# A change to a kernel

A Trainium2 kernel in raw Bass for eight cores. Each change is traced through the code before it is run; then its result is given, and at the end why.

## The inputs

From the reference program:

~~~python
D_MODEL = 1024
BATCH = 2
SEQ = 16384
DEPTH = 1
DEC_BATCH = 32
DEC_SEQ = 32
PAST_LEN = 2048
D_MIX = D_MODEL
W_A = D_MIX // 2
W_B = D_MIX - W_A
CONV_W = 3
HIST_C = CONV_W - 1
POOL_WINDOWS = (2, 4, 8, 16)
N_GROUPS_B = len(POOL_WINDOWS)
GC = W_B // N_GROUPS_B
HIST_P = max(POOL_WINDOWS) - 1
PLE_DIM = 256
PROJ_W = 4 * W_A + 2 * W_B
EPS = 1e-6
def setup_inputs(seed: int = 0) -> dict:
    key = jax.random.key(seed)
    ks = jax.random.split(key, 20)
    f32 = jnp.float32
    nrm = lambda k, shape, s: jax.random.normal(k, shape, f32) * s
    return {
        "x_prompt": nrm(ks[0], (BATCH, SEQ, D_MODEL), 1.0),
        "x_sample": nrm(ks[1], (DEC_BATCH, DEC_SEQ, D_MODEL), 1.0),
        "cache_conv": nrm(ks[2], (DEPTH, DEC_BATCH, HIST_C, W_A), 1.0),
        "cache_pool": nrm(ks[3], (DEPTH, DEC_BATCH, HIST_P, W_B), 1.0),
        "p_prompt": nrm(ks[4], (DEPTH, BATCH, SEQ, PLE_DIM), 1.0),
        "p_sample": nrm(ks[5], (DEPTH, DEC_BATCH, DEC_SEQ, PLE_DIM), 1.0),
        "g_mix": 1.0 + nrm(ks[6], (DEPTH, D_MODEL), 0.05),
        "w_in": nrm(ks[7], (DEPTH, D_MODEL, PROJ_W), D_MODEL ** -0.5),
        "conv_w": nrm(ks[8], (DEPTH, CONV_W, W_A), CONV_W ** -0.5),
        "conv_b": nrm(ks[9], (DEPTH, W_A), 0.02),
        "pool_w": nrm(ks[10], (DEPTH, N_GROUPS_B, GC, GC), GC ** -0.5),
        "pool_scale": 1.0 + nrm(ks[11], (DEPTH, W_B), 0.1),
        "w_out": nrm(ks[12], (DEPTH, D_MIX, D_MODEL), D_MIX ** -0.5),
        "g_ple": 1.0 + nrm(ks[13], (DEPTH, D_MODEL), 0.05),
        "w_ple_gate": nrm(ks[14], (DEPTH, D_MODEL, D_MODEL), D_MODEL ** -0.5),
        "w_ple": nrm(ks[15], (DEPTH, PLE_DIM, D_MODEL), PLE_DIM ** -0.5),
        "g_final": 1.0 + nrm(ks[16], (D_MODEL,), 0.05),
    }
~~~

## The kernel

This version passes the check below. Parts that the changes do not touch are left out, as marked.

~~~python
import numpy as np
from contextlib import ExitStack
import concourse.bass as bass
import concourse.mybir as mybir
from concourse.bass_utils import run_bass_kernel_spmd
F32 = mybir.dt.float32
BF16 = mybir.dt.bfloat16
AF = mybir.ActivationFunctionType
ALU = mybir.AluOpType
D = 1024
PLE = 256
EPS = 1e-6
HALO = 16
NCORES = 8
def build(NPS):
    NT = NPS + 1
    SPOS = NPS
    NPTOK = NPS * 512
    NQ = 4 * NPS + 1
    NXN, NXO = 4, 4
    nc = bass.Bass("TRN2", target_bir_lowering=False)
    def din(name, shape):
        return nc.dram_tensor(name, shape, F32, kind="ExternalInput").ap()
    def dout(name, shape):
        return nc.dram_tensor(name, shape, F32, kind="ExternalOutput").ap()
# ... lines 26 to 35 left out
    pool_w = din("pool_w", [4, 128, 128])
    prm_in = din("prm", [128, 36])
    gfin_in = din("gfin", [128, D])
    icnt_in = din("icnt", [128, 4, 16])
    ident_in = nc.dram_tensor("ident", [128, 128], BF16, kind="ExternalInput").ap()
    yp = dout("yp", [NPTOK, D])
    ys = dout("ys", [128, D])
    sconv_p = dout("sconv_p", [128, 4, 2])
    spool_p = dout("spool_p", [128, 4, 15])
    sconv_s = dout("sconv_s", [128, 4, 4, 2])
    spool_s = dout("spool_s", [128, 4, 4, 15])
    es = ExitStack()
    with es:
        def sb(name, shape, dt):
            return es.enter_context(nc.sbuf_tensor(name, shape, dt))
        def psum(name, shape, dt):
            return es.enter_context(nc.psum_tensor(name, shape, dt))
        def sem(name):
            return es.enter_context(nc.semaphore(name))
        xn = sb("xn", [128, NXN, D], F32)
        xo = sb("xo", [128, NXO, D], F32)
        pin = sb("pin", [128, 2, 512], F32)
        winA = sb("winA", [128, 4, 8, 512], BF16)
        winB = sb("winB", [128, 4, 8, 256], BF16)
        woutb = sb("woutb", [128, 8, D], BF16)
        wgb = sb("wgb", [128, 8, D], BF16)
        wpb = sb("wpb", [128, 2, D], BF16)
        pwb = sb("pwb", [128, 4, 128], BF16)
        prm = sb("prm_sb", [128, 36], F32)
        gfin = sb("gfin_sb", [128, D], F32)
        icnt = sb("icnt_sb", [128, 4, 16], F32)
        idb = sb("idb", [128, 128], BF16)
        nh = sb("nh", [128, 1], F32)
        hn = [sb(f"hn{i}", [128, D], BF16) for i in range(2)]
        hb = sb("hb", [128, D], BF16)
        hnT = [sb(f"hnT{i}", [128, 8, 512], BF16) for i in range(2)]
        hnTh = sb("hnTh", [128, 8, HALO], BF16)
        yT = [sb(f"yT{i}", [128, 8, 512], BF16) for i in range(2)]
        hbT = sb("hbT", [128, 8, 128], BF16)
        pT = [sb(f"pT{i}", [128, 2, 512], BF16) for i in range(2)]
        th = sb("th0", [128, D], F32)
        UP = [sb(f"UP{c}", [128, 1, 2 + 512], F32) for c in range(4)]
        VP = [sb(f"VP{g}", [128, 1, 16 + 512], F32) for g in range(4)]
        US = [sb(f"US{c}", [128, 4, 2 + 32], F32) for c in range(4)]
        VS = [sb(f"VS{g}", [128, 4, 16 + 32], F32) for g in range(4)]
        tA2 = sb("tA2", [128, 512], F32)
        tA3 = sb("tA3", [128, 512], F32)
        tB1 = sb("tB1", [128, 512], F32)
        sA = sb("sA", [128, 16 + 512], F32)
        sB = sb("sB", [128, 16 + 512], F32)
        tB3 = sb("tB3", [128, 512], BF16)
        t16 = sb("t16", [128, 16], F32)
        t16h = sb("t16h", [128, 16], F32)
        st1 = sb("st1", [128, NQ], F32)
        st2 = sb("st2", [128, NQ], F32)
        st3 = sb("st3", [128, NQ], F32)
        sth = sb("sth", [128, 1], F32)
        TR = psum("TR", [128, 1024], BF16)
        NB = 7
        PB = [psum(f"PB{i}", [128, 512], F32) for i in range(NB)]
        d_xn = [sem(f"d_xn{i}") for i in range(NXN)]
        d_xo = [sem(f"d_xo{i}") for i in range(NXO)]
        d_y = [sem(f"d_y{i}") for i in range(NXO)]
        d_p, d_prm, d_idb, d_halo, d_cache = sem("d_p"), sem("d_prm"), sem("d_idb"), sem("d_halo"), sem("d_cache")
        d_gfin, d_icnt = sem("d_gfin"), sem("d_icnt")
        d_statep, d_states = sem("d_statep"), sem("d_states")
        pe_a, pe_b, pe_m = sem("pe_projA"), sem("pe_projB"), sem("pe_poolmm")
        pe_hA, pe_hB = sem("pe_haloA"), sem("pe_haloB")
        pe_th, pe_tn, pe_to = sem("pe_trhalo"), sem("pe_trN"), sem("pe_trO")
        pe_w, pe_g, pe_p = sem("pe_wout"), sem("pe_gate"), sem("pe_ple")
        a_hsq, a_hhn, a_hh, a_hv = sem("a_halosq"), sem("a_halohn"), sem("a_haloh"), sem("a_halov")
        a_u, a_z, a_c, a_v, a_zb = sem("a_u"), sem("a_siluA"), sem("a_conv0"), sem("a_v"), sem("a_siluB")
        a_sq1, a_hn1, a_sq2, a_hb = sem("a_sq1"), sem("a_hn1"), sem("a_sq2"), sem("a_hb")
        a_sq3, a_th = sem("a_sq3"), sem("a_tanh")
        v_hst, v_hT, v_hu, v_hn = sem("v_halost"), sem("v_haloT"), sem("v_halou"), sem("v_hn1")
        a_warm = sem("a_warm")
        v_u, v_c1, v_c2, v_y = sem("v_u"), sem("v_conv1"), sem("v_conv2"), sem("v_bconv")
        v_s, v_t16, v_pl, v_m = sem("v_sum"), sem("v_t16"), sem("v_pooled"), sem("v_mixB")
        v_s1, v_s2, v_s3 = sem("v_st1"), sem("v_st2"), sem("v_st3")
        v_nT, v_oT = sem("v_hnT"), sem("v_hbT")
        v_add, v_gp, v_fin = sem("v_add"), sem("v_gateple"), sem("v_fin")
        g_nh, g_hpw, g_pT = sem("g_nh"), sem("g_halopow"), sem("g_pT")
        g_ya, g_uh, g_vh, g_s = sem("g_ya"), sem("g_uhist"), sem("g_vhist"), sem("g_sum")
        g_p1, g_p2, g_p3, g_add = sem("g_pow1"), sem("g_pow2"), sem("g_pow3"), sem("g_add")
        def is_s(i):
            return i == SPOS
        def nsub(i):
            return 1 if is_s(i) else 4
        def ntok(i):
            return 128 if is_s(i) else 512
        def dims(i):
            return (4, 32) if is_s(i) else (1, 512)
        q0 = [sum(nsub(t) for t in range(i)) for i in range(NT + 1)]
        tile_of = [i for i in range(NT) for j in range(nsub(i))]
        prompts = [i for i in range(NT) if not is_s(i)]
        FIRST, LAST = prompts[0], prompts[-1]
        def rows_of(q):
            i = tile_of[q]
            return None if is_s(i) else prompts.index(i) * 512 + (q - q0[i]) * 128
        def prompts_before(i):
            return len([t for t in prompts if t < i])
        NU = 4 * NT
        w_at, tr_at = {}, {}
        for i in range(NT):
            for j in range(nsub(i)):
                w_at[4 * (i + 1) + j] = q0[i] + j
                if i >= 1:
                    tr_at[4 * (i - 1) + j] = q0[i] + j
        g_at = {n + 1: q for n, q in w_at.items()}
        NALL = max(g_at) + 1
        norm_at = {}
        for n, q in tr_at.items():
            norm_at.setdefault(n if n < 4 else n - 1, []).append(q)
        def gof(n):
            return 3 - n % 4
        def gp_done(q):
            return 2 * q + 2
        def cw(jj, c):
            col = 16 + jj * 4 + c
            return prm[:, col:col + 1]
        def cbias(c):
            return prm[:, 28 + c:29 + c]
        def pscale(g):
            return prm[:, 32 + g:33 + g]
        yT1f = yT[1][:].bitcast(F32).rearrange("p k n -> p (k n)")
        stg_views = [yT1f[:, 0:1024], yT1f[:, 1024:2048], th[:, :], gfin[:, :],
                     pin[:, :, :].rearrange("p k t -> p (k t)")] + [xo[:, s, :] for s in range(NXO)]
        NV = len(stg_views)
        V_YT, V_TH, V_GFIN, V_PIN, V_XO = (0, 1), 2, 3, 4, 5
        d_stg = [sem(f"d_stg{i}") for i in range(NV)]
        s_stg = [sem(f"s_stg{i}") for i in range(NV)]
        first = [("in", 0, s) for s in range(6)] + [("pool", 0)]
        first += [("in", c, s) for c in range(1, 4) for s in range(6)] + [("out", k) for k in range(8)]
        rest = [("gate", k) for k in range(8)] + [("ple", k) for k in range(2)]
        rest_views = [V_XO + 1, V_XO + 2, V_XO + 3, V_GFIN]
        stages = first + rest
        view_of = {w: n % NV for n, w in enumerate(first)}
        view_of.update({w: rest_views[n % 4] for n, w in enumerate(rest)})
        use_no = {}
        STG_USES = [0] * NV
# ... lines 176 to 178 left out
        def stage_src(w):
            if w[0] == "in":
                return w_in[6 * w[1] + w[2]]
            if w[0] == "out":
                return w_out[w[1] * 128:(w[1] + 1) * 128, :]
            if w[0] == "gate":
                return w_gate[w[1] * 128:(w[1] + 1) * 128, :]
            if w[0] == "ple":
                return w_ple[w[1] * 128:(w[1] + 1) * 128, :]
            return pool_w.rearrange("g c d -> c g d")
        def stage_view(w):
            v = stg_views[view_of[w]]
            if w[0] == "pool":
                return v[:, 0:512].rearrange("p (g n) -> p g n", g=4)
            return v
        def in_parts(w):
            c, st = w[1], w[2]
            v = stage_view(w)
            if st < 4:
                return [(2 * st + r, v[:, r * 512:(r + 1) * 512], winA[:, c, 2 * st + r, :]) for r in range(2)]
            return [(4 * (st - 4) + r, v[:, r * 256:(r + 1) * 256], winB[:, c, 4 * (st - 4) + r, :]) for r in range(4)]
        def wait_landed(e, w):
            e.wait_ge(d_stg[view_of[w]], 16 * use_no[w])
        def wait_converted(e, w):
            e.wait_ge(s_stg[view_of[w]], use_no[w])
        def consumed(w):
            return s_stg[view_of[w]]
        bank_no, bank_free = {}, []
        tr_no, tr_free = {}, []
        def use_bank(name, free):
            bank_no[name] = len(bank_free)
            bank_free.append(free)
        def use_tr(name, free):
            tr_no[name] = len(tr_free)
            tr_free.append(free)
# ... lines 214 to 216 left out
        for n in range(NALL):
            c = n % 4
            if n < NU:
                use_bank(("A", n, 0), (a_u, n + 1))
                use_bank(("A", n, 1), (v_u, n + 1))
                if n == 0:
                    use_bank(("A", n, 2), (a_z, n + 1))
                    use_bank(("A", n, 3), (v_y, n + 1))
                if n < 4:
                    use_bank(("hA", n, 0), (a_hh, c + 1))
                    use_bank(("hA", n, 1), (v_hu, c + 1))
                if n >= 4 and n in tr_at:
                    use_tr(("N", tr_at[n]), (v_nT, tr_at[n] + 1))
            if n == NU:
                use_bank(("M", n - 1), (v_m, n))
            if n in g_at:
                q = g_at[n]
                for hf in range(2):
                    use_bank(("G", q, hf), (a_th, 2 * q + hf + 1))
                for hf in range(2):
                    use_bank(("P", q, hf), (v_gp, 2 * q + hf + 1))
            if n < NU:
                if n >= 1:
                    use_bank(("M", n - 1), (v_m, n))
                    use_bank(("A", n, 2), (a_z, n + 1))
                    use_bank(("A", n, 3), (v_y, n + 1))
            if n in w_at:
                q = w_at[n]
                for hf in range(2):
                    use_bank(("W", q, hf), (v_add, 2 * q + hf + 1))
            if n < NU:
                if n < 4:
                    use_bank(("hB", n), (a_hv, c + 1))
                use_bank(("B", n, 0), (a_v, n + 1))
                use_bank(("B", n, 1), (a_zb, n + 1))
                if n < 4 and n in tr_at:
                    use_tr(("N", tr_at[n]), (v_nT, tr_at[n] + 1))
            if n in w_at:
                use_tr(("O", w_at[n]), (v_oT, w_at[n] + 1))
        def bank(*name):
            return PB[bank_no[name] % NB]
        def U_of(i, c):
            return US[c] if is_s(i) else UP[c]
        def V_of(i, g):
            return VS[g] if is_s(i) else VP[g]
        def v3(ap, i):
            return ap.rearrange("p (s t) -> p s t", s=dims(i)[0])
        def sv(buf, i):
            S_, T_ = dims(i)
            return buf[:, 0:S_ * (16 + T_)].rearrange("p (s t) -> p s t", s=S_)
        def sums(i, g):
            S_, T_ = dims(i)
            V, a3, b3 = V_of(i, g), sv(sA, i), sv(sB, i)
            W = 2 ** (g + 1)
            lo = 16 - (W - 2)
            steps = [(a3[:, :, lo:16 + T_], V[:, :, lo:16 + T_], V[:, :, lo - 1:15 + T_])]
            src, dst, sh = a3, b3, 2
            while 2 * sh <= W:
                lo = 16 - (W - 2 * sh)
                steps.append((dst[:, :, lo:16 + T_], src[:, :, lo:16 + T_], src[:, :, lo - sh:16 + T_ - sh]))
                src, dst, sh = dst, src, 2 * sh
            return steps, src
        def g_sums_before(n):
            return 7 * (n // 4) + (0, 4, 7, 7)[n % 4]
        def v_sums_before(n):
            return 3 * (n // 4) + (0, 0, 0, 2)[n % 4]
        def tensor_program(e):
            def take(*name):
                n = bank_no[name]
                if n >= NB:
                    e.wait_ge(*bank_free[n - NB])
                return PB[n % NB]
            def take_tr(*name):
                n = tr_no[name]
                if n >= 1:
                    e.wait_ge(*tr_free[n - 1])
            def proj(dst, wts, c, r, src, n, done):
                for k in range(8):
                    mm = e.matmul(dst[:, 0:n], lhsT=wts[:, c, k, r * 128:(r + 1) * 128], rhs=src[:, k, 0:n],
                                  start=(k == 0), stop=(k == 7))
                mm.then_inc(done, 1)
            def proj_as_landed(n):
                T, src = ntok(0), hnT[0]
                dst = [take("A", n, r) for r in range(4)]
                for k in range(8):
                    if k % 2 == 0:
                        wait_converted(e, ("in", 0, k // 2))
                    for r in range(4):
                        mm = e.matmul(dst[r][:, 0:T], lhsT=winA[:, 0, k, r * 128:(r + 1) * 128], rhs=src[:, k, 0:T],
                                      start=(k == 0), stop=(k == 7))
                        if k == 7:
                            mm.then_inc(pe_a, 1)
            def transposes(src, k0, k1, rows):
                for k in range(k0, k1):
                    t = e.transpose(out=TR[:, k * 128:k * 128 + rows], in_=src[0:rows, k * 128:(k + 1) * 128],
                                    identity=idb[0:rows, 0:rows])
                return t
            def n_transposes(q):
                if q < 4:
                    e.wait_ge(v_hn, q + 1)
                else:
                    e.wait_ge(a_hn1, q - 3)
                take_tr("N", q)
                transposes(hn[q % 2], 0, 8, 128).then_inc(pe_tn, 1)
            def o_transposes(q):
                take_tr("O", q)
                e.wait_ge(a_hb, 2 * q + 1)
                transposes(hb, 0, 4, 128)
                e.wait_ge(a_hb, 2 * q + 2)
                transposes(hb, 4, 8, 128).then_inc(pe_to, 1)
            def pool_mm(n):
                T = ntok(n // 4)
                e.wait_ge(v_pl, n + 1)
                b = take("M", n)
                if n == 0:
                    wait_converted(e, ("pool", 0))
                e.matmul(b[:, 0:T], lhsT=pwb[:, gof(n), :], rhs=tB3[:, 0:T], start=True, stop=True).then_inc(pe_m, 1)
            def wout(q):
                i = tile_of[q]
                j = q - q0[i]
                e.wait_ge(g_ya, 4 * i + 4)
                e.wait_ge(v_m, 4 * i + 4)
                if q == 0:
# ... lines 340 to 347 left out
            def gate(q):
                e.wait_ge(v_oT, q + 1)
                if q == 0:
                    for k in range(8):
                        wait_converted(e, ("gate", k))
                for hf in range(2):
                    b = take("G", q, hf)
                    for k in range(8):
                        mm = e.matmul(b[:, :], lhsT=hbT[:, k, :], rhs=wgb[:, k, hf * 512:(hf + 1) * 512],
                                      start=(k == 0), stop=(k == 7))
                    mm.then_inc(pe_g, 1)
# ... lines 359 to 377 left out
            for n in range(NALL):
                i, c = n // 4, n % 4
                if n < NU:
                    T = ntok(i)
# ... lines 382 to 392 left out
                    if n < 4:
                        e.wait_ge(v_hT, 1)
                        for r in range(2):
                            proj(take("hA", n, r), winA, c, r, hnTh, HALO, pe_hA)
                    if n >= 4 and n in tr_at:
                        n_transposes(tr_at[n])
                if n == NU:
                    pool_mm(n - 1)
                if n in g_at:
                    gate(g_at[n])
                    ple(g_at[n])
                if n < NU:
                    if n >= 1:
                        pool_mm(n - 1)
                        for r in (2, 3):
                            proj(take("A", n, r), winA, c, r, src, T, pe_a)
                if n in w_at:
                    wout(w_at[n])
                if n < NU:
                    if n < 4:
                        wait_converted(e, ("in", c, 4))
# ... lines 414 to 416 left out
                    proj(take("B", n, 1), winB, c, 1, src, T, pe_b)
                    if n < 4 and n in tr_at:
                        n_transposes(tr_at[n])
                if n in w_at:
                    o_transposes(w_at[n])
        def scalar_program(e):
            def square1(q):
                e.wait_ge(d_xn[q % NXN], 16 * (q // NXN + 1))
                if q < 4:
                    junk = woutb[:, q, :]
                else:
                    junk = hn[q % 2][:, :]
                    e.wait_ge(pe_tn, q - 1)
                    e.wait_ge(pe_th, 1)
                e.activation(out=junk, in_=xn[:, q % NXN, :], func=AF.Square,
                             accum_out=st1[:, q:q + 1]).then_inc(a_sq1, 1)
            def scale1(q):
                e.wait_ge(g_p1, q + 1)
                e.activation(out=hn[q % 2][:, :], in_=xn[:, q % NXN, :], func=AF.Copy,
                             scale=st1[:, q:q + 1]).then_inc(a_hn1, 1)
            def cast_h(q):
                if q >= 1:
                    e.wait_ge(pe_to, q)
                for hf in range(2):
                    e.wait_ge(v_add, 2 * q + hf + 1)
                    e.activation(out=hb[:, hf * 512:(hf + 1) * 512], in_=xo[:, q % NXO, hf * 512:(hf + 1) * 512],
                                 func=AF.Copy).then_inc(a_hb, 1)
            def square2(q):
                if q == 0:
                    e.wait_ge(s_stg[V_TH], STG_USES[V_TH])
                else:
                    e.wait_ge(a_sq3, q)
                e.activation(out=th[:, :], in_=xo[:, q % NXO, :], func=AF.Square,
                             accum_out=st2[:, q:q + 1]).then_inc(a_sq2, 1)
            def tanh(q):
                e.wait_ge(g_p2, q + 1)
                for hf in range(2):
                    e.wait_ge(pe_g, 2 * q + hf + 1)
                    e.activation(out=th[:, hf * 512:(hf + 1) * 512], in_=bank("G", q, hf)[:, :], func=AF.Tanh,
                                 scale=st2[:, q:q + 1]).then_inc(a_th, 1)
            def square3(q):
                e.wait_ge(g_add, q + 1)
                e.activation(out=th[:, :], in_=xo[:, q % NXO, :], func=AF.Square,
                             accum_out=st3[:, q:q + 1]).then_inc(a_sq3, 1)
            def u_copy(n):
                i, c = n // 4, n % 4
                T, T_ = ntok(i), dims(i)[1]
                if is_s(i):
                    e.wait_ge(d_cache, 16 * 8)
                elif i != FIRST:
                    e.wait_ge(g_uh, 4 * (prompts_before(i) - 1) + c + 1)
                e.wait_ge(pe_a, 4 * n + 1)
                e.activation(out=U_of(i, c)[:, :, 2:2 + T_], in_=v3(bank("A", n, 0)[:, 0:T], i),
                             func=AF.Copy).then_inc(a_u, 1)
            def conv0(n):
                i, c = n // 4, n % 4
                T, T_ = ntok(i), dims(i)[1]
                e.wait_ge(g_ya, n)
                e.wait_ge(v_u, n + 1)
                e.activation(out=v3(tA3[:, 0:T], i), in_=U_of(i, c)[:, :, 0:T_], func=AF.Identity, scale=cw(0, c),
                             bias=cbias(c)).then_inc(a_c, 1)
            def silu_a(n):
                T = ntok(n // 4)
                e.wait_ge(pe_a, 4 * n + 3)
                e.activation(out=tA2[:, 0:T], in_=bank("A", n, 2)[:, 0:T], func=AF.Silu).then_inc(a_z, 1)
            def v_copy(n):
                i, g = n // 4, gof(n)
                T, T_ = ntok(i), dims(i)[1]
                if is_s(i):
                    e.wait_ge(d_cache, 16 * 8)
                elif i != FIRST:
                    e.wait_ge(g_vh, 4 * (prompts_before(i) - 1) + n % 4 + 1)
                e.wait_ge(pe_b, 2 * n + 1)
                e.activation(out=V_of(i, g)[:, :, 16:16 + T_], in_=v3(bank("B", n, 0)[:, 0:T], i),
                             func=AF.Copy).then_inc(a_v, 1)
            def silu_b(n):
                T = ntok(n // 4)
                e.wait_ge(v_m, n)
                e.wait_ge(pe_b, 2 * n + 2)
                e.activation(out=tB1[:, 0:T], in_=bank("B", n, 1)[:, 0:T], func=AF.Silu).then_inc(a_zb, 1)
            def convert(w, out, **scaled):
                wait_landed(e, w)
                e.activation(out=out, in_=stage_view(w), func=AF.Copy, **scaled).then_inc(consumed(w), 1)
            def convert_in(w):
                wait_landed(e, w)
                parts = in_parts(w)
                for k, view, out in parts:
                    a = e.activation(out=out, in_=view, func=AF.Copy, scale=prm[:, k:k + 1])
                    if k == parts[-1][0]:
                        a.then_inc(consumed(w), 1)
# ... lines 507 to 522 left out
            for n in range(NALL):
                i, c = n // 4, n % 4
                if n < NU:
                    u_copy(n)
                    if n < 4:
# ... lines 528 to 535 left out
                for q in norm_at.get(n, []):
                    square1(q)
                if n < NU:
                    silu_a(n)
                for q in norm_at.get(n, []):
# ... lines 541 to 547 left out
                if n in w_at:
                    cast_h(w_at[n])
                if n < NU:
                    if n < 4:
                        e.wait_ge(pe_hB, c + 1)
                        e.activation(out=VP[gof(n)][:, 0, 0:16], in_=bank("hB", n)[:, 0:HALO],
                                     func=AF.Copy).then_inc(a_hv, 1)
                    v_copy(n)
                if n == 4:
                    convert(("gate", 3), wgb[:, 3, :], scale=prm[:, 11:12])
                if n in w_at:
                    square2(w_at[n])
                if n < NU:
                    silu_b(n)
                if n < 3:
# ... lines 563 to 566 left out
        def vector_program(e):
            def stat1(q):
                e.wait_ge(a_sq1, q + 1)
                e.tensor_scalar(out=st1[:, q:q + 1], in0=st1[:, q:q + 1], scalar1=1.0 / D, scalar2=EPS, op0=ALU.mult,
                                op1=ALU.add).then_inc(v_s1, 1)
            def stat2(q):
                e.wait_ge(a_sq2, q + 1)
                e.tensor_scalar(out=st2[:, q:q + 1], in0=st2[:, q:q + 1], scalar1=4.0 / D, scalar2=4.0 * EPS,
                                op0=ALU.mult, op1=ALU.add).then_inc(v_s2, 1)
            def stat3(q):
                e.wait_ge(a_sq3, q + 1)
                e.tensor_scalar(out=st3[:, q:q + 1], in0=st3[:, q:q + 1], scalar1=1.0 / D, scalar2=EPS, op0=ALU.mult,
                                op1=ALU.add).then_inc(v_s3, 1)
            def copy_hnT(q):
                i = tile_of[q]
                j = q - q0[i]
                e.wait_ge(pe_tn, q + 1)
                e.tensor_copy(out=hnT[i % 2][:, :, j * 128:(j + 1) * 128],
                              in_=TR[:, :].rearrange("p (k t) -> p k t", k=8)).then_inc(v_nT, 1)
            def copy_hbT(q):
                e.wait_ge(pe_to, q + 1)
                if q >= 1:
                    e.wait_ge(pe_g, 2 * q)
                e.tensor_copy(out=hbT[:], in_=TR[:, :].rearrange("p (k t) -> p k t", k=8)).then_inc(v_oT, 1)
            def add_out(q):
                e.wait_ge(d_xo[q % NXO], 16 * (q // NXO + 1))
                for hf in range(2):
                    x = xo[:, q % NXO, hf * 512:(hf + 1) * 512]
                    e.wait_ge(pe_w, 2 * q + hf + 1)
                    e.tensor_tensor(out=x, in0=bank("W", q, hf)[:, :], in1=x, op=ALU.add).then_inc(v_add, 1)
            def gate_ple(q):
                for hf in range(2):
                    t = th[:, hf * 512:(hf + 1) * 512]
                    e.wait_ge(a_th, 2 * q + hf + 1)
                    e.wait_ge(pe_p, 2 * q + hf + 1)
                    e.scalar_tensor_tensor(out=t, in0=t, scalar=1.0, in1=bank("P", q, hf)[:, :], op0=ALU.add,
                                           op1=ALU.mult).then_inc(v_gp, 1)
            def final(q):
                x = xo[:, q % NXO, :]
                if q == 0:
                    e.wait_ge(d_gfin, 16)
                e.wait_ge(g_p3, q + 1)
                e.scalar_tensor_tensor(out=x, in0=x, scalar=st3[:, q:q + 1], in1=gfin[:], op0=ALU.mult,
                                       op1=ALU.mult).then_inc(v_fin, 1)
            def halo_u(n):
                c = n % 4
                e.wait_ge(a_hh, c + 1)
                e.wait_ge(pe_hA, 2 * c + 2)
                e.tensor_tensor(out=UP[c][:, 0, 0:2], in0=bank("hA", n, 1)[:, HALO - 2:HALO],
                                in1=t16h[:, HALO - 2:HALO], op=ALU.mult).then_inc(v_hu, 1)
            def u_mul(n):
                i, c = n // 4, n % 4
                T, T_ = ntok(i), dims(i)[1]
                U = U_of(i, c)
                e.wait_ge(a_u, n + 1)
                e.wait_ge(pe_a, 4 * n + 2)
                e.tensor_tensor(out=U[:, :, 2:2 + T_], in0=v3(bank("A", n, 1)[:, 0:T], i),
                                in1=U[:, :, 2:2 + T_], op=ALU.mult).then_inc(v_u, 1)
            def taps(n):
                i, c = n // 4, n % 4
                T, T_ = ntok(i), dims(i)[1]
                U, t3 = U_of(i, c), v3(tA3[:, 0:T], i)
                e.wait_ge(a_c, n + 1)
                e.scalar_tensor_tensor(out=t3, in0=U[:, :, 1:1 + T_], scalar=cw(1, c), in1=t3, op0=ALU.mult,
                                       op1=ALU.add).then_inc(v_c1, 1)
                e.wait_ge(v_c1, n + 1)
                e.scalar_tensor_tensor(out=t3, in0=U[:, :, 2:2 + T_], scalar=cw(2, c), in1=t3, op0=ALU.mult,
                                       op1=ALU.add).then_inc(v_c2, 1)
            def b_mul(n):
                T = ntok(n // 4)
                e.wait_ge(v_c2, n + 1)
                e.wait_ge(pe_a, 4 * n + 4)
                e.tensor_tensor(out=tA3[:, 0:T], in0=bank("A", n, 3)[:, 0:T], in1=tA3[:, 0:T],
                                op=ALU.mult).then_inc(v_y, 1)
            def window_sum(n):
                i, g = n // 4, gof(n)
                e.wait_ge(a_v, n + 1)
                for s, (out, in0, in1) in enumerate(sums(i, g)[0]):
                    if s > 0:
                        e.wait_ge(v_s, v_sums_before(n) + s)
                    e.tensor_tensor(out=out, in0=in0, in1=in1, op=ALU.add).then_inc(v_s, 1)
            def pooled(n):
                i, g = n // 4, gof(n)
                T, T_ = ntok(i), dims(i)[1]
                V, fin = V_of(i, g), sums(i, g)[1]
                W = 2 ** (g + 1)
                if g < 2:
                    e.wait_ge(v_s, v_sums_before(n) + g + 1)
                else:
                    e.wait_ge(g_s, g_sums_before(n) + g + 1)
                e.wait_ge(pe_m, n)
                p = e.scalar_tensor_tensor(out=v3(tB3[:, 0:T], i), in0=fin[:, :, 16:16 + T_], scalar=1.0 / W,
                                           in1=V[:, :, 16:16 + T_], op0=ALU.mult, op1=ALU.subtract)
                if i == FIRST:
                    e.wait_ge(d_icnt, 16)
                    p.then_inc(v_t16, 1)
                    e.tensor_tensor(out=t16[:], in0=fin[:, 0, 16:32], in1=icnt[:, g, :],
                                    op=ALU.mult).then_inc(v_t16, 1)
                    e.wait_ge(v_t16, 2 * (n - 4 * FIRST) + 2)
                    p = e.tensor_tensor(out=tB3[:, 0:16], in0=t16[:], in1=V[:, 0, 16:32], op=ALU.subtract)
                p.then_inc(v_pl, 1)
            def mix_b(n):
                i, g = n // 4, gof(n)
                T = ntok(i)
                if n == 4:
                    e.wait_ge(s_stg[0], STG_USES[0])
                    e.wait_ge(s_stg[1], STG_USES[1])
                e.wait_ge(a_zb, n + 1)
                e.wait_ge(pe_m, n + 1)
                e.scalar_tensor_tensor(out=yT[i % 2][:, 4 + g, 0:T], in0=bank("M", n)[:, 0:T],
                                       scalar=pscale(g), in1=tB1[:, 0:T], op0=ALU.mult, op1=ALU.mult).then_inc(v_m, 1)
            def convert_in(w):
                wait_landed(e, w)
                parts = in_parts(w)
                for k, view, out in parts:
                    t = e.tensor_scalar(out=out, in0=view, scalar1=prm[:, k:k + 1], scalar2=None, op0=ALU.mult)
                    if k == parts[-1][0]:
                        t.then_inc(consumed(w), 1)
            def convert(w, out, scalar1):
                wait_landed(e, w)
                e.tensor_scalar(out=out, in0=stage_view(w), scalar1=scalar1, scalar2=None,
                                op0=ALU.mult).then_inc(consumed(w), 1)
            def scale1(q):
                e.wait_ge(g_p1, q + 1)
                if q >= 2:
                    e.wait_ge(pe_tn, q - 1)
                e.tensor_scalar(out=hn[q % 2][:, :], in0=xn[:, q % NXN, :], scalar1=st1[:, q:q + 1], scalar2=None,
                                op0=ALU.mult).then_inc(v_hn, 1)
            stat1(0)
            stat1(1)
            scale1(0)
            stat1(2)
            scale1(1)
            copy_hnT(0)
            stat1(3)
            scale1(2)
            copy_hnT(1)
            scale1(3)
            copy_hnT(2)
            e.wait_ge(d_prm, 16)
            convert_in(("in", 0, 0))
            copy_hnT(3)
            e.wait_ge(a_hsq, 1)
            e.tensor_scalar(out=sth[0:HALO, :], in0=sth[0:HALO, :], scalar1=1.0 / D, scalar2=EPS, op0=ALU.mult,
                            op1=ALU.add).then_inc(v_hst, 1)
            convert_in(("in", 0, 2))
            e.wait_ge(pe_th, 1)
            e.tensor_copy(out=hnTh[:], in_=TR[:, :].rearrange("p (k t) -> p k t", k=8)[:, :, 0:HALO]).then_inc(v_hT, 1)
            convert_in(("in", 0, 4))
            for n in range(NALL):
                i, c = n // 4, n % 4
                if n - 1 in w_at:
                    copy_hbT(w_at[n - 1])
                    stat2(w_at[n - 1])
                if n == 5:
                    for k in (0, 1):
                        convert(("ple", k), wpb[:, k, :], 0.5)
                if n < NU:
                    if n < 4:
                        halo_u(n)
                    u_mul(n)
                if 1 <= n <= NU:
                    pooled(n - 1)
                if n < NU:
                    if n >= 4 and n in tr_at:
                        copy_hnT(tr_at[n])
                    if n < 3:
                        convert_in(("in", n + 1, 0))
                    taps(n)
                if n == NU:
                    mix_b(n - 1)
                if n in g_at:
                    gate_ple(g_at[n])
                if 1 <= n < NU:
                    mix_b(n - 1)
                for q in norm_at.get(n, []):
                    stat1(q)
                if n < 3:
                    convert_in(("in", n + 1, 1))
                if n < NU:
                    b_mul(n)
                if n < 3:
                    convert_in(("in", n + 1, 3))
                    convert_in(("in", n + 1, 4))
                if n == 4:
                    for k in (0, 2):
                        convert(("gate", k), wgb[:, k, :], prm[:, 8 + k:9 + k])
                if n in w_at:
                    add_out(w_at[n])
                if n == 4:
                    for k in (4, 6):
                        convert(("gate", k), wgb[:, k, :], prm[:, 8 + k:9 + k])
                if n in g_at:
                    stat3(g_at[n])
                    final(g_at[n])
                if n < NU and gof(n) < 2:
                    window_sum(n)
                if n < 4 and n in tr_at:
                    copy_hnT(tr_at[n])
        def gpsimd_program(e):
            def power(sem_in, val, col, done):
                e.wait_ge(sem_in, val)
                e.tensor_tensor(out=col, in0=col, in1=nh[:, :], op=ALU.pow).then_inc(done, 1)
            def pow1(q):
                power(v_s1, q + 1, st1[:, q:q + 1], g_p1)
            def pow2(q):
                power(v_s2, q + 1, st2[:, q:q + 1], g_p2)
            def pow3(q):
                power(v_s3, q + 1, st3[:, q:q + 1], g_p3)
            def cast_p(i):
                T = ntok(i)
                e.wait_ge(d_p, 16 * (i + 1))
                if i >= 2:
                    e.wait_ge(pe_p, 2 * q0[i - 1])
                e.tensor_copy(out=pT[i % 2][:, :, 0:T], in_=pin[:, :, 0:T]).then_inc(g_pT, 1)
            def mix_a(n):
                i, c = n // 4, n % 4
                T, T_ = ntok(i), dims(i)[1]
                if n == 4:
                    e.wait_ge(s_stg[0], STG_USES[0])
                    e.wait_ge(s_stg[1], STG_USES[1])
                e.wait_ge(a_z, n + 1)
                e.wait_ge(v_y, n + 1)
                e.tensor_tensor(out=yT[i % 2][:, c, 0:T], in0=tA3[:, 0:T], in1=tA2[:, 0:T],
                                op=ALU.mult).then_inc(g_ya, 1)
                if not is_s(i) and i != LAST:
                    U = UP[c]
                    e.tensor_copy(out=U[:, :, 0:2], in_=U[:, :, T_:T_ + 2]).then_inc(g_uh, 1)
            def window_sum(n):
                i, g = n // 4, gof(n)
                e.wait_ge(a_v, n + 1)
                e.wait_ge(v_pl, n)
                for s, (out, in0, in1) in enumerate(sums(i, g)[0]):
                    if s > 0:
                        e.wait_ge(g_s, g_sums_before(n) + s)
                    e.tensor_tensor(out=out, in0=in0, in1=in1, op=ALU.add).then_inc(g_s, 1)
            def v_hist(n):
                i = n // 4
                if not is_s(i) and i != LAST:
                    V, T_ = VP[gof(n)], 512
                    e.wait_ge(v_pl, n + 1)
                    e.tensor_copy(out=V[:, :, 0:16], in_=V[:, :, T_:T_ + 16]).then_inc(g_vh, 1)
            def add_gate(q):
                x = xo[:, q % NXO, :]
                e.wait_ge(v_gp, 2 * q + 2)
                e.tensor_tensor(out=x, in0=x, in1=th[:, :], op=ALU.add).then_inc(g_add, 1)
            def convert(w, out):
                wait_landed(e, w)
                e.tensor_copy(out=out, in_=stage_view(w)).then_inc(consumed(w), 1)
            e.memset(nh[:], -0.5).then_inc(g_nh, 1)
            e.wait_ge(g_nh, 1)
            for q in range(q0[1]):
                pow1(q)
            e.wait_ge(v_hst, 1)
            e.tensor_tensor(out=sth[0:HALO, :], in0=sth[0:HALO, :], in1=nh[0:HALO, :], op=ALU.pow).then_inc(g_hpw, 1)
            convert(("pool", 0), pwb[:])
            for n in range(NALL):
                i, c = n // 4, n % 4
                if n - 1 in w_at:
                    pow2(w_at[n - 1])
                if 1 <= n <= NU:
                    v_hist(n - 1)
                for q in norm_at.get(n, []):
                    pow1(q)
                if n in g_at:
                    add_gate(g_at[n])
                if n < NU:
                    mix_a(n)
                if n == 3:
                    for k in range(8):
                        convert(("out", k), woutb[:, k, :])
                if n in g_at:
                    pow3(g_at[n])
                if n % 4 == 0 and 1 <= i <= NT:
                    cast_p(i - 1)
                if n < NU and gof(n) >= 2:
                    window_sum(n)
        def sync_program(e):
            def x_src(q):
                r = rows_of(q)
                return xs if r is None else xp[HALO + r:HALO + r + 128, :]
            def load_xn(q):
                if q >= NQ:
                    return
                if NXN <= q < NXN + 4:
                    e.wait_ge(v_hn, q - NXN + 1)
                elif q >= NXN + 4:
                    e.wait_ge(a_hn1, q - NXN - 3)
                e.dma_start(out=xn[:, q % NXN, :], in_=x_src(q)).then_inc(d_xn[q % NXN], 16)
            def load_xo(q):
                if q >= NQ:
                    return
                if q < NXO:
                    e.wait_ge(s_stg[V_XO + q], STG_USES[V_XO + q])
                else:
                    e.wait_ge(d_y[q % NXO], 16 * (q // NXO))
                e.dma_start(out=xo[:, q % NXO, :], in_=x_src(q)).then_inc(d_xo[q % NXO], 16)
            def load_p(i):
                if i >= NT:
                    return
                if i == 0:
                    e.wait_ge(s_stg[V_PIN], STG_USES[V_PIN])
                else:
                    e.wait_ge(g_pT, i)
                if is_s(i):
                    e.dma_start(out=pin[:, :, 0:128], in_=psT).then_inc(d_p, 16)
                else:
                    e.dma_start(out=pin[:], in_=ppT[prompts.index(i)]).then_inc(d_p, 16)
            def store_y(q):
                r = rows_of(q)
                e.wait_ge(v_fin, q + 1)
                e.dma_start(out=ys if r is None else yp[r:r + 128, :], in_=xo[:, q % NXO, :]).then_inc(d_y[q % NXO], 16)
            def load_stage(w):
                if use_no[w] > 1:
                    e.wait_ge(consumed(w), use_no[w] - 1)
                elif view_of[w] == V_XO + 3:
                    e.wait_ge(a_hhn, 1)
                e.dma_start(out=stage_view(w), in_=stage_src(w)).then_inc(d_stg[view_of[w]], 16)
            def load_in(c, s0, s1):
                for st in range(s0, s1):
                    load_stage(("in", c, st))
            def states(n):
                i, c = n // 4, n % 4
                T_ = dims(i)[1]
                g = gof(n)
                if i == LAST:
                    e.wait_ge(v_u, n + 1)
                    e.dma_start(out=sconv_p[:, c, :], in_=UP[c][:, 0, T_:T_ + 2]).then_inc(d_statep, 16)
                    e.wait_ge(a_v, n + 1)
                    e.dma_start(out=spool_p[:, g, :], in_=VP[g][:, 0, T_ + 1:T_ + 16]).then_inc(d_statep, 16)
                if is_s(i):
                    e.wait_ge(v_u, n + 1)
                    e.dma_start(out=sconv_s[:, c, :, :], in_=US[c][:, :, T_:T_ + 2]).then_inc(d_states, 16)
                    e.wait_ge(a_v, n + 1)
                    e.dma_start(out=spool_s[:, g, :, :], in_=VS[g][:, :, T_ + 1:T_ + 16]).then_inc(d_states, 16)
            load_xn(0)
            e.dma_start(out=idb[:], in_=ident_in).then_inc(d_idb, 16)
# ... lines 904 to 935 left out
            for c in range(4):
                e.dma_start(out=US[c][:, :, 0:2], in_=cconvT[:, c, :, :]).then_inc(d_cache, 16)
                e.dma_start(out=VS[c][:, :, 1:16], in_=cpoolT[:, c, :, :]).then_inc(d_cache, 16)
            load_xo(1)
            e.wait_ge(s_stg[V_GFIN], STG_USES[V_GFIN])
            e.dma_start(out=gfin[:], in_=gfin_in).then_inc(d_gfin, 16)
            for n in range(4, NALL):
                i, c = n // 4, n % 4
                if n < NU:
                    for q in norm_at.get(n + 1, []):
                        load_xn(q)
                if n >= 6 and n - 2 in w_at:
                    store_y(w_at[n - 2])
                if n in w_at:
                    load_xo(w_at[n] + 2)
                if n % 4 == 1:
                    load_p(i)
                if n < NU:
                    states(n)
            store_y(NQ - 1)
# ... lines 956 to 961 left out
            def _(e):
                tensor_program(e)
            @block.scalar
            def _(e):
                scalar_program(e)
            @block.vector
            def _(e):
                vector_program(e)
            @block.gpsimd
            def _(e):
                gpsimd_program(e)
            @block.sync
            def _(e):
                sync_program(e)
    return nc
def _prep_inputs(inp, NPS):
# ... lines 978 to 981 left out
    NPTOK = NPS * 512
    B, SEQ, _ = x_prompt.shape
# ... lines 984 to 1032 left out
def _assemble(results, meta, NPS):
    B, SEQ, cps = meta
    NPTOK = NPS * 512
# ... lines 1036 to 1040 left out
    sp_s = np.empty((1, 32, 15, 512), np.float32)
    for c, r in enumerate(results):
        b, ch = divmod(c, cps)
        y_prompt[b, ch * NPTOK:(ch + 1) * NPTOK] = r["yp"]
# ... lines 1045 to 1051 left out
_NC_CACHE = {}
def _run(inp, NPS):
    maps, meta = _prep_inputs(inp, NPS)
    if NPS not in _NC_CACHE:
        _NC_CACHE[NPS] = build(NPS)
    res = run_bass_kernel_spmd(_NC_CACHE[NPS], maps, core_ids=list(range(NCORES)))
    return _assemble(res.results, meta, NPS)
def kernel(**inputs):
    return _run(inputs, 8)
~~~

## The check

Each version is built for the chip and then run in the instruction-level simulator with its race detector on. The run must end, and the outputs must be finite and agree with the reference within bounds. A version can fail by a data race, a semaphore race, a deadlock, NaN or inf, wrong values, a read of memory that it has not written, or a refusal by the build. The simulator fills memory that was never written with NaN and refuses most reads of bytes that still belong to an earlier tile.

## Change 1, to the kernel above

~~~diff
--- before.py
+++ after.py
@@ -90,6 +90,7 @@
         st2 = sb("st2", [128, NQ], F32)
         st3 = sb("st3", [128, NQ], F32)
         sth = sb("sth", [128, 1], F32)
+        sI = sb("sI", [128, 4], F32)
         TR = psum("TR", [128, 1024], BF16)
         NB = 7
         PB = [psum(f"PB{i}", [128, 512], F32) for i in range(NB)]
@@ -115,7 +116,8 @@
         v_nT, v_oT = sem("v_hnT"), sem("v_hbT")
         v_add, v_gp, v_fin = sem("v_add"), sem("v_gateple"), sem("v_fin")
         g_nh, g_hpw, g_pT = sem("g_nh"), sem("g_halopow"), sem("g_pT")
-        g_ya, g_uh, g_vh, g_s = sem("g_ya"), sem("g_uhist"), sem("g_vhist"), sem("g_sum")
+        v_si, v_sc = sem("v_suminit"), sem("v_scan")
+        g_ya, g_uh, g_vh = sem("g_ya"), sem("g_uhist"), sem("g_vhist")
         g_p1, g_p2, g_p3, g_add = sem("g_pow1"), sem("g_pow2"), sem("g_pow3"), sem("g_add")
         def is_s(i):
             return i == SPOS
@@ -276,8 +278,10 @@
                 steps.append((dst[:, :, lo:16 + T_], src[:, :, lo:16 + T_], src[:, :, lo - sh:16 + T_ - sh]))
                 src, dst, sh = dst, src, 2 * sh
             return steps, src
-        def g_sums_before(n):
-            return 7 * (n // 4) + (0, 4, 7, 7)[n % 4]
+        def inits_before(n):
+            return 2 * (n // 4) + min(n % 4, 2)
+        def scans_before(n):
+            return sum(dims(m // 4)[0] for m in range(n) if gof(m) >= 2)
         def v_sums_before(n):
             return 3 * (n // 4) + (0, 0, 0, 2)[n % 4]
         def tensor_program(e):
@@ -645,6 +649,18 @@
                     if s > 0:
                         e.wait_ge(v_s, v_sums_before(n) + s)
                     e.tensor_tensor(out=out, in0=in0, in1=in1, op=ALU.add).then_inc(v_s, 1)
+            def running_sum(n):
+                i, g = n // 4, gof(n)
+                S_, T_ = dims(i)
+                V, W, fin = V_of(i, g), 2 ** (g + 1), sums(i, g)[1]
+                e.wait_ge(a_v, n + 1)
+                e.tensor_reduce(out=sI[:, 0:S_], in_=V[:, :, 16 - W:16], axis=mybir.AxisListType.X,
+                                op=ALU.add).then_inc(v_si, 1)
+                e.wait_ge(v_si, inits_before(n) + 1)
+                for s in range(S_):
+                    e.tensor_tensor_scan(out=fin[:, s, 16:16 + T_], data0=V[:, s, 16:16 + T_],
+                                         data1=V[:, s, 16 - W:16 + T_ - W], initial=sI[:, s:s + 1],
+                                         op0=ALU.add, op1=ALU.subtract).then_inc(v_sc, 1)
             def pooled(n):
                 i, g = n // 4, gof(n)
                 T, T_ = ntok(i), dims(i)[1]
@@ -653,7 +669,7 @@
                 if g < 2:
                     e.wait_ge(v_s, v_sums_before(n) + g + 1)
                 else:
-                    e.wait_ge(g_s, g_sums_before(n) + g + 1)
+                    e.wait_ge(v_sc, scans_before(n + 1))
                 e.wait_ge(pe_m, n)
                 p = e.scalar_tensor_tensor(out=v3(tB3[:, 0:T], i), in0=fin[:, :, 16:16 + T_], scalar=1.0 / W,
                                            in1=V[:, :, 16:16 + T_], op0=ALU.mult, op1=ALU.subtract)
@@ -761,6 +777,8 @@
                     final(g_at[n])
                 if n < NU and gof(n) < 2:
                     window_sum(n)
+                elif n < NU:
+                    running_sum(n)
                 if n < 4 and n in tr_at:
                     copy_hnT(tr_at[n])
         def gpsimd_program(e):
@@ -792,14 +810,6 @@
                 if not is_s(i) and i != LAST:
                     U = UP[c]
                     e.tensor_copy(out=U[:, :, 0:2], in_=U[:, :, T_:T_ + 2]).then_inc(g_uh, 1)
-            def window_sum(n):
-                i, g = n // 4, gof(n)
-                e.wait_ge(a_v, n + 1)
-                e.wait_ge(v_pl, n)
-                for s, (out, in0, in1) in enumerate(sums(i, g)[0]):
-                    if s > 0:
-                        e.wait_ge(g_s, g_sums_before(n) + s)
-                    e.tensor_tensor(out=out, in0=in0, in1=in1, op=ALU.add).then_inc(g_s, 1)
             def v_hist(n):
                 i = n // 4
                 if not is_s(i) and i != LAST:
@@ -813,6 +823,7 @@
             def convert(w, out):
                 wait_landed(e, w)
                 e.tensor_copy(out=out, in_=stage_view(w)).then_inc(consumed(w), 1)
+            e.memset(VS[3][:, :, 0:1], 0.0)
             e.memset(nh[:], -0.5).then_inc(g_nh, 1)
             e.wait_ge(g_nh, 1)
             for q in range(q0[1]):
@@ -839,8 +850,6 @@
                     pow3(g_at[n])
                 if n % 4 == 0 and 1 <= i <= NT:
                     cast_p(i - 1)
-                if n < NU and gof(n) >= 2:
-                    window_sum(n)
         def sync_program(e):
             def x_src(q):
                 r = rows_of(q)
~~~

### Trace

1. The hunks in order.
 - `sI` [128,4] F32 is added in SBUF.
 - `v_si` and `v_sc` are added, and `g_s` is dropped.
 - `inits_before` and `scans_before` replace `g_sums_before`.
 - `running_sum` is added on Vector. It reads V, writes `sI` and columns 16 onward of sA/sB, and increments `v_si` and `v_sc`.
 - `pooled` for g >= 2 waits on `v_sc` instead of `g_s`.
 - The Vector loop calls `running_sum` where gof(n) >= 2.
 - The gpsimd `window_sum` and its call are removed.
 - gpsimd gains `e.memset(VS[3][:, :, 0:1], 0.0)` with no increment of its own.

2. Space. In KiB, the large tensors xn through th plus tA2, tA3, tB1 and tB3 come to 180, which is 184320 bytes per partition. The rest (prm 144, icnt 256, idb 256, nh 4, hnTh 256, UP 8224, VP 8448, US 2176, VS 3072, sA and sB 4224, t16 pair 128, st1 to st3 396, sth 4) adds 27588. That makes 211908, and `sI` makes 211924. The Trainium skill puts usable SBUF at about 208 KiB, 212992 bytes. Rounding each odd size up to 32 bytes gives 212192, still under. Semaphores grow by one net, to about 97.

3. Arithmetic of the scan. With op0 add and op1 subtract, the state becomes state + V[t] - V[t-W]. The initial value is the sum of V[16-W..15].
 - W=16: the first output is sum V[0..15] + V[16] - V[0] = sum V[1..16], sixteen terms.
 - W=8: sum V[8..15] + V[16] - V[8] = sum V[9..16].
 - Both match the removed window sums, where `lo - 1` reached back to column 1 for W=16.
 - Last trip, t=527, W=16: it subtracts V[511] and holds V[512..527]. `data1` is V[0:512], length 512, the same as `data0`.
 - Could rounding drift matter? 512 steps of fp32 on values of order a few units leave errors of about 1e-5, far below the bf16 rounding of tB3.

4. Column 0 is newly read for g=3. Who writes it?
 - VP[3]: the halo copy `out=VP[gof(n)][:, 0, 0:16]` covers it for tile 0, and `v_hist` copies `V[:, :, 0:16]` for later tiles.
 - VS[3]: the cache DMA fills only `1:16`, so the new memset is the only writer. At n=32, gof is 3, so VS[3] is the right buffer. For n=33, W=8 reads from column 8, inside the loaded range.
 - No NaN enters from there.

5. Is the memset ordered before the Vector read at n=32? It has no increment, but `memset(nh)` follows on the same queue with `then_inc(g_nh, 1)`, and gpsimd then waits on that. pow1 then increments `g_p1`, on which Vector waits in scale1(0). The Trainium skill calls the GpSimd queue strict FIFO, and says each core starts the next instruction only after finishing its own share. A completed nh memset therefore has every core past the VS memset. Both touch all 128 partitions. The remaining exposure is how a detector credits an increment to an earlier instruction on this engine. `convert_in` relies on the same coverage for ACT and Vector, though not for Pool. The memset's bytes do not overlap the cache DMA or `v_copy`, which starts at 16.

6. Semaphore counts. Inits occur at n%4 = 0 and 1.
 - n=0 waits 1, n=1 waits 2, n=4 waits 3, n=32 waits 17, n=33 waits 18. Increments agree.
 - `v_sc`: pooled(0) waits scans_before(1)=1; pooled(1) waits 2; pooled(4) waits 3; pooled(29) waits 16; pooled(32) waits 20, sixteen plus four S scans; pooled(33) waits 24.
 - Each semaphore is incremented only by Vector and waited on at all-done values.

7. Same-engine hazards.
 - Reduce to scan through `sI` is a pointer-scalar read-after-write. The skill warns that such a value is read stale without a semaphore, and `e.wait_ge(v_si, inits_before(n) + 1)` closes it.
 - Next overwrite of `sI`: running_sum(n+1) comes after pooled(n), which waited for all scans of n.
 - The final buffer is sB for g=3, sA for g=2, sB for g=1 and sA for g=0. The removed gpsimd `wait_ge(v_pl, n)` guarded these against pooled(n-1). In iteration 2, pooled(1) reads sA and window_sum(2) then writes sA. Between them mix_b(1) waits pe_m >= 2, and pool_mm(1) waited v_pl >= 2, so that read has finished. The same chain covers n=1 and n=4, and n=32, where the S layout shifts rows across the buffers.

8. Reads of V against its writers.
 - `a_v >= n+1` is raised after ACT's `v_copy`, which on later tiles waited on `g_vh` and on S on `d_cache`; in tile 0 the halo copy precedes it on ACT.
 - Could `v_hist` overwrite columns 0:16 under the scan? It waits `v_pl >= n+1`, raised by pooled(n) after all scans; the reduce preceded those by `v_si`.

9. Waits lost on gpsimd for other engines' work: a_v and v_pl. mix_a writes yT, whose older reader is wout of tile i-2. Its v_y wait follows pe_a 4n+4, issued by PE after that wout. add_gate, cast_p and the powers carry their own waits. Nothing leaned on the removed pair.

10. Deadlock. Vector now stops at the end of n%4 = 0 and 1 for a_v n+1.
 - n=0: v_copy(0) needs pe_b 1; bank B0 is index 7 and needs A(0,0) freed by a_u 1. Its conversions by Vector precede the loop.
 - n=1: B(1,0) is index 17 and needs index 10, A(1,1), freed by v_u 2, raised earlier in Vector's iteration.
 - Steady state with gates and wout: B0 needs P(q,0), freed by gate_ple in the same Vector iteration. wout's banks need a_th. cast_h needs v_add from add_out, also earlier.
 - copy_hnT for n<4 comes after running_sum, and PE's transposes come after its B projections.
 - Parts of scalar_program, sync_program and tensor_program are left out; the printed order shows no cycle.

11. Operand rules. The scan takes SBUF fp32 inputs all starting at partition 0, so no quadrant mismatch arises. `initial` is a [128,1] fp32 scalar. The reduce takes [128,S_,W] along X into [128,S_], fp32. The memset is in SBUF on gpsimd. The skill does not list which ops the scan takes.

12. Weighing. No fault was followed to a failure. The riskiest new access is Vector's read of VS[3] column 0 at n=32, closed by FIFO order behind `memset(nh)` and the `g_nh` wait. Next is reuse of sA/sB, closed by mix_b's `pe_m` wait. The forecast is that the version passes, with small risk left in the detector's view of the memset and the scan's acceptance by the build.

Verdict before the run: it passes the check (chance of passing: 85 in 100).

### Result

The version passed the check. It also gave the right result on a Trainium2 chip.

## Why change 1 passed

A near version read memory that it had not written, or went out of bounds:

~~~text
RuntimeError: Attempt to read data for sbuf tensor VS3 (id: 47) accessed memory that's partially uninitialized
~~~

From that version to this one:

~~~diff
--- before.py
+++ after.py
@@ -824,4 +824,5 @@
                 wait_landed(e, w)
                 e.tensor_copy(out=out, in_=stage_view(w)).then_inc(consumed(w), 1)
+            e.memset(VS[3][:, :, 0:1], 0.0)
             e.memset(nh[:], -0.5).then_inc(g_nh, 1)
             e.wait_ge(g_nh, 1)
~~~

The riskiest place is column 0 of `VS[3]`. At n=32, gof is 3 and W is 16, so `running_sum` reads `V[:, :, 16 - W:16]`, which is columns 0 to 15, and the scans take `data1` from columns 0 to 31. The cache DMA fills only `VS[c][:, :, 1:16]`, and `v_copy` writes columns 16 to 47. The removed window sum never touched column 0: for W=16, `lo` is 2 and `lo - 1` is 1. That bound protected the kernel before the change.

The near version differs only by lacking `e.memset(VS[3][:, :, 0:1], 0.0)`. Its message names VS3 as "partially uninitialized", which fits columns 1 to 15 written and column 0 not. The message names no instruction; likely it is the `tensor_reduce`, the first to read that column.

The value hardly matters: column 0 enters the initial sum and is subtracted at the first output. It must still be written and finite. The memset carries no increment. `memset(nh)` follows it on the in-order GpSimd queue on the same partitions, gpsimd waits for `g_nh`, and `scale1(0)` on Vector waits for `g_p1`. The deciding rule, that every byte a Vector instruction reads must first be written, comes from the check and the message; the column bounds come from the code.

The trace in hindsight. The forecast was right. Step 4 decided it: it found column 0 newly read for g=3, the DMA filling only `1:16`, and the memset as the only writer. Step 5 gave the order that makes the memset visible to Vector.

One count is off. Step 2 says "about 97" semaphores; the printed declarations give 98 after the change, counting nine each of `d_stg` and `s_stg`. The byte totals 211908, 211924 and 212192 recount exactly, as do the `v_si` and `v_sc` values and banks 7 and 17.

The pass settles step 5's doubt about the detector and step 11's about the build accepting the scan. Step 10's bank numbers assume that left-out lines 214 to 216 take no bank, and its freedom from deadlock covers only the printed order.

To carry over. When a window sum is rewritten as a running sum that subtracts the element W back, check the lowest column each read now reaches against every buffer's fill, including the one loaded from a cache, and find a writer ordered before the first read.
